# A change to a kernel

A Trainium2 kernel in raw Bass. Each change is traced through the code before it is run; then its result is given, and at the end why.

## The inputs

From the reference program:

~~~python
D_MODEL = 1024
BATCH = 1
SEQ = 256
DEPTH = 2
CTX_LEN = 256
GRID_W = 64
N_MIXERS = 2
N_HEADS = 8
HEAD_DIM = 64
V_DIM = 2 * HEAD_DIM
QK_WIDTH = N_HEADS * 2 * HEAD_DIM
V_WIDTH = N_HEADS * V_DIM
ROPE_THETA = 10000.0
ROPE_PAIRS = HEAD_DIM // 4
N_FOURIER_GROUPS = 4
FOURIER_GROUP = D_MODEL // N_FOURIER_GROUPS
D_FF = 2816
N_MOD = 9
Q_BLOCK = 128
EPS = 1e-6
N_ATTN_LAYERS = (DEPTH + N_MIXERS - 1) // N_MIXERS
N_FOURIER_LAYERS = DEPTH // N_MIXERS
DEPTH_2 = 1
CHUNK = 64
SB_BLOCK = 128
SB_HEADS = 8
SB_HEAD_DIM = 64
SB_WIDTH = SB_HEADS * SB_HEAD_DIM
RET_HEADS = 8
RET_QK_DIM = 64
RET_V_DIM = 128
RET_QK_WIDTH = RET_HEADS * RET_QK_DIM
RET_V_WIDTH = RET_HEADS * RET_V_DIM
IN_COLS = 3 * SB_WIDTH + 2 * RET_QK_WIDTH + 2 * RET_V_WIDTH
N_BRANCHES = 2
ROPE_BASE = 10000.0
N_GROUPS = 4
EXPERTS_PER_GROUP = 4
N_EXPERTS = N_GROUPS * EXPERTS_PER_GROUP
TOP_K_IN_GROUP = 2
D_FF_EXPERT = 512
_drawn_inputs = setup_inputs
def setup_inputs(seed=0):
    out = dict(first_inputs(seed))
    for name, value in second_inputs(seed + 1).items():
        if name != "x":
            out[name + "_2"] = value
    return out
def setup_inputs(seed=0):
    import zlib
    import numpy as np
    out = dict(_drawn_inputs(seed))
    spreads = {}
    factors = {'attn_q_g': 3.68,
     'attn_k_g': 4.026,
     'attn_lam_q1': 3.816,
     'attn_lam_k1': 5.071,
     'attn_lam_q2': 3.929,
     'attn_lam_k2': 8.0,
     'norm_mix_g_2': 2.679,
     'b_gate_2': 6.304,
     'ret_norm_g_2': 5.062,
     'norm_ffn_g_2': 3.184,
     'b_group_router_2': 4.149,
     'b_expert_router_2': 4.061,
     'norm_final_g_2': 2.841}
    for name, (base, spread) in spreads.items():
        noise = np.random.default_rng([zlib.crc32(name.encode()), seed]).standard_normal(out[name].shape)
        drawn = base * np.exp(spread * noise) if base else spread * noise
        out[name] = __import__('jax').numpy.asarray(drawn.astype(out[name].dtype))
    for name, factor in factors.items():
        out[name] = (out[name] * factor).astype(out[name].dtype)
    return out
~~~

## The kernel

This version passes the check below. Parts that the changes do not touch are left out, as marked.

~~~python
from contextlib import ExitStack
import numpy as np
import concourse.bass as bass
from concourse import mybir
F32 = mybir.dt.float32
F32R = mybir.dt.float32r
ALU = mybir.AluOpType
ACT = mybir.ActivationFunctionType
AX_X = mybir.AxisListType.X
P = 128
D = 1024
KD = D // P
SEQ = 256
# ... lines 14 to 19 left out
U = 4
HEADS = 8
# ... lines 22 to 26 left out
MOD_FIRST = 3 * D // MOD_W
# ... lines 28 to 46 left out
FOURIER_GROUPS = 4
# ... lines 48 to 65 left out
PAIR_DOWN = 2 * DOWN_SLABS
PAIRS = N_EXPERTS // 2
SMALL = 4
ROOT_MEAN = 1.0 / 32
assert ROOT_MEAN ** 2 * D == 1.0
MIX = 5
QUART = 6
QUARTER = P // 4
HALF = P // 2
MIX_FROM = 2 * P + HALF
XG_SLOTS = 4 * P
# ... lines 77 to 83 stand in the diff
TILES = 4
TILE = P // TILES
K_BATCHES = HEADS // TILES
K_SPREAD_BANK = ((5, 2, 3, 6), (7, 2, 3, 6))
EARLY_UNITS = 10
UNITS = 2 * HEADS
TURN_BANK = (6, 7, 4, 5)
Z_AT = (1, 9, 17, 26)
SOFT_AT = (2, 10, 19, 27)
SUM_AT = (5, 13, 22, 30)
# ... lines 94 to 100 stand in the diff
RG_AT = 44
RET_SUM_AT = 43
ROOT_AT = 43
SPREAD_AT = (45, 47)
RET_SCALE = {45: (0, 1), 46: (2, 3), 47: (4, 5), 48: (6, 7)}
RET_GATE_AT = 45
HEAD_BATCHES = HEADS // TILES
HEAD_PAIRS = HEADS // 2
RET_BESIDE = 6
DECAY_AT = RET_AT - 2 + 2 * U
DEC_W = SEQ + P
# ... lines 112 to 119 left out
CONST = {}
_at = 0
for _name, _n in (("ident", P), ("ones", P), ("row_sums", 2 * ROW_BATCH), ("quad_sums", ROW_TILES * ROW_BATCH), ("one_row", 44), ("first", 4), ("blk64", P), ("after", P),
                  ("half_sums", K_BATCHES * TILE), ("head_sums", HEAD_BATCHES * TILE), ("keep", DEC_W), ("cosA", SEQ), ("sinA", SEQ), ("cosB", SEQ), ("sinB", SEQ)):
# ... lines 124 to 137 left out
def make_constants():
# ... lines 139 to 151 left out
    before = (i[:, None] < i[None, :]).astype(np.float32)
# ... lines 153 to 169 left out
    put("cosA", np.cos(ang.astype(np.float64)))
    put("sinA", np.where((i % 64 < 32)[:, None], -1.0, 1.0) * np.sin(ang.astype(np.float64)))
    freq32 = (np.float32(10000.0) ** (-(np.arange(32, dtype=np.float32)) / 32)).astype(np.float32)
    ang = (t[None, :].astype(np.float32) * freq32[i % 32][:, None]).astype(np.float32)
    put("cosB", np.cos(ang.astype(np.float64)))
    put("sinB", np.where((i % 64 < 32)[:, None], -1.0, 1.0) * np.sin(ang.astype(np.float64)))
# ... lines 176 to 183 left out
    dft_d = np.concatenate([np.cos(a), np.sin(a), np.cos(angles(n, np.array([P]))), np.zeros((256, 1))], 1) / 16
    a = angles(n, np.arange(SPEC_W))
    dft_n = np.concatenate([np.cos(a), -np.sin(a)], 1) / 16
# ... lines 187 to 217 left out
def stream():
    def ffn(name):
        for t, size in enumerate(THIRDS):
# ... lines 221 to 233 left out
    yield "rq", 1, KD
    yield "sbv", 1, KD
    yield "rk", 1, KD
# ... lines 237 to 242 left out
def build(nc, t, out):
    ph = phases()
    names = [s[0] for s in stream()]
    def next_nk(name):
        i = names.index(name) + 1
        return ph[names[i]][2] if i < len(names) else 0
    with ExitStack() as ctx:
# ... lines 250 to 319 left out
        x_rstd = [sb(f"x_rstd{i}", 4 * BOTH, at=at) for i, at in enumerate((region, region + 4 * KD * BOTH))]
# ... lines 321 to 328 left out
        A = At(region)
        QKW = SEQ + BOTH
        qk = A("qk", HEADS * QKW)
# ... lines 332 to 335 left out
        k_turned = sb("k_turned", TILES * SEQ, at=rv_at)
# ... lines 337 to 346 left out
        tq = A("tq", QKW)
        tr = A("tr", QKW)
# ... lines 349 to 353 left out
        A = At(region)
# ... lines 355 to 361 left out
        A = At(region)
# ... lines 363 to 365 left out
        rq = A("rq", 4 * SEQ)
        rk = A("rk", 4 * SEQ)
# ... lines 368 to 378 left out
        A = At(region)
# ... lines 380 to 402 left out
        assert CONST["cosA"][0] + KD * P == N_CONST
        xg_mix = sb("xg_mix", KD * P, at=cst_at + 4 * CONST["cosA"][0])
        raw_more = sb("raw_more", U * SLOT, at=nhi_at)
        ps = ctx.enter_context(nc.psum_tensor("ps", [P, 8 * 512], F32))
        def bank(b, n=512, first=0, parts=slice(0, P)):
            return ps[parts, 512 * b + first:512 * b + first + n]
        rope_table = cst[:, CONST["cosA"][0]:CONST["cosA"][0] + 2 * SEQ]
# ... lines 410 to 414 left out
        evacuated = sem("evacuated")
# ... lines 416 to 439 left out
        head_shifted = in_x
        def times_shifted(n):
            return 32 + 16 * TILES * (n // TILES + 1)
        ret_shifted = in_x[0:2]
        def times_ret_shifted(j):
            return times_shifted(2 * HEADS - 1) + 2 * 16 * TILES * (j // 2 + 1)
        x_squared = sem("x_squared")
        in_vec = sem("in_vec")
        in_const = sem("in_const")
# ... lines 449 to 468 left out
        def tn(name, n=0):
            if name not in TINY:
                TINY[name] = (sum(w for _, w in TINY.values()), n)
# ... lines 472 to 526 left out
        split_no = {i: q for q, i in enumerate(SPLIT)}
# ... lines 528 to 570 left out
        def y_sent(b, n):
            return 2 * Y_ORDER.index(b) + n + 1
# ... lines 573 to 576 left out
        def const(name, cols_=None):
            at, n = CONST[name]
            return cst[:, at:at + (n if cols_ is None else cols_)]
# ... lines 580 to 604 left out
        def value_bank(n):
            return {UNITS - 4: 1, UNITS - 3: 4, UNITS - 2: 5}.get(n, 2)
# ... lines 607 to 610 left out
        def root_rows(h):
            return qk[:, h * QKW + SEQ:h * QKW + 2 * SEQ]
# ... lines 613 to 615 left out
        def q_pair(h):
            slot = (h + 2) % Q_RING
            return q_pairs[:, slot * 2 * SEQ:(slot + 1) * 2 * SEQ]
# ... lines 619 to 623 left out
        def turned_ret(j, i):
            return nt[:, (2 * (j % 2) + i) * SEQ:(2 * (j % 2) + i + 1) * SEQ]
        def tile_sums(h):
            return const("head_sums")[:, TILE * (h // TILES):TILE * (h // TILES + 1)]
# ... lines 628 to 676 left out
        def turned_tokens(x, g):
            at = g * BOTH + H_COLS.start
            return x[0:P - 1, at + SEQ:at:-1]
        def shift_column(rest):
            return nhi[:, :].rearrange("p (k n) -> p k n", k=KD)[:, :, BOTH + rest:BOTH + rest + 1]
        def shift_of(c, s):
            at = 72 * c + 24 * s
            return modc[:, at:at + KD].unsqueeze(2)
        S = {}
        def stage_sem(name):
            if name not in S:
# ... lines 688 to 694 stand in the diff
                     "rot_done", "z_done", "sp_done", "lk_done", "suf_done",
                     "arg_done", "w_exp", "sbo_done", "sb_hi", "sb_lo",
                     "rs_done", "rw_done", "ro_done", "ro_spread", "ro_sq", "ro_ss", "ro_var", "ro_rstd", "ro_full", "ro_hi", "ro_lo",
                     "gate_raw", "gate_done", "mix_full", "mix_hi", "mix_lo",
                     "xt_turned", "xt_sq", "xt_hi", "xt_lo", "rt_ps", "rt_max", "rt_onehot", "rt_counts",
                     "rt_order", "rt_place", "rt_exp", "rt_e2", "rt_weights", "ws_ps", "ws_ready", "sm_ps", "sm_done",
                     "g_ps", "g_hi", "g_lo", "m_silu", "m_hidden", "m_turned", "mh_hi_done", "mh_lo_done",
                     "yo_hi", "yo_lo", "sc_done", "x_added", "ys_added", "fin_out"):
            stage_sem(name)
        def vector_rows():
            pairs = []
# ... lines 706 to 708 left out
                              ("ret_norm", t["ret_norm_g_2"]), ("b_gate", t["b_gate_2"])):
                n = src.shape[0] * src.shape[1] // P
                pairs.append((vrow[VEC[name]:VEC[name] + n, 0:P], src.rearrange("a (k p) -> (a k) p", p=P)))
            for half in range(2):
                for name, src in (("q_g", t["attn_q_g"]), ("k_g", t["attn_k_g"])):
                    pairs.append((vrow[VEC[name]:VEC[name] + 1, 64 * half:64 * half + 64], src))
            pairs.append((vrow[VEC["sub_g"]:VEC["sub_g"] + 1, 0:P], t["attn_sub_g"]))
            for l in range(2):
                pairs.append((vrow[0:72, (1 + l) * P:(2 + l) * P], t["b_mod"][l, :].rearrange("(k p) -> k p", p=P)))
            return pairs
        beside0 = ph["rq"][0]
# ... lines 720 to 725 stand in the diff
                sp.dma_start(dst.rearrange("p (k n) -> p k n", k=KD), k128(t["w_mod"][l])[:, :, bass.ds(m * MOD_W, MOD_W)]).then_inc(landed_, 16)
            def slab(r, u, nk, src, first=False):
                if not first:
                    sp.wait_ge(lo_ready, U * (r - 1) + u + 1)
                sp.dma_start(raw[:, u * SLOT:u * SLOT + nk * P].rearrange("p (k n) -> p k n", k=nk), src).then_inc(landed[u], 16)
            def cols_of(w, c):
                return k128(w)[:, :, bass.ds(c * P, P)]
            def first_slab(u):
                slab(0, u, KD, cols_of(t["ffn1_w_gu"][0], u // 2 + (D_FF // P if u % 2 else 0)), first=True)
            def first_unit(m):
                mod_unit(0, UNIT_ORDER[m], mod_early[m][:, :], slot_landed[m])
            for i, src in enumerate((t["ctx"], t["x"])):
# ... lines 738 to 751 left out
            def shift_ret(j):
                sp.wait_ge(evacuated, U * ph["rk"][0] + j + 1)
                if j >= 2:
                    sp.wait_ge(S["rot_done"], 2 * (j - 1))
                for i, x in enumerate((rq, rk)):
                    shift(turned_ret(j, i), x[:, j * SEQ:(j + 1) * SEQ], ret_shifted[j % 2])
            def shifts_ret(name):
                def before(c):
                    T = beside_at(name) + c
                    if T in RET_SHIFT_AT:
                        shift_ret(RET_SHIFT_AT.index(T))
# ... lines 763 to 800 left out
            def late_units(js):
                for j in js:
# ... lines 803 to 806 left out
                    l, m, dst, landed_, _ = row_unit(MOD_FIRST + j)
                    mod_unit(l, m, dst[:, :], landed_)
            def ffn(name, w_gu, w_d, mods=False, ahead=None):
                at = 0
                for th, size in enumerate(THIRDS):
                    if ahead:
                        ahead(th)
                    r0, rounds, _ = ph[f"{name}.up{th}"]
# ... lines 815 to 830 left out
                    r0, rounds, _ = ph[f"{name}.down{th}"]
                    for i in range(rounds):
                        for u in range(U):
                            c = U * i + u
                            if mods and th == len(THIRDS) - 1:
                                late_units({KD - 2: (0, 1), KD - 1: (2, 3)}.get(c, ()))
# ... lines 837 to 841 left out
            def plain(name, w, c0, nk=KD, after=None, before=None):
                r0, rounds, _ = ph[name]
                for i in range(rounds):
                    for u in range(U):
                        c = c0 + U * i + u
                        if before:
                            before(U * i + u)
                        slab(r0 + i, u, nk, k128(w)[:, :, c * P:(c + 1) * P])
                        if after:
                            after(U * i + u)
            w = t["attn_w_qkv"][0]
            def late_loads(c):
                late_units({1: (4,), 2: (5,), 3: (6, 7)}.get(c, ()))
                if c == 3:
                    sp.wait_ge(mod_summed, QUADS)
                    sp.dma_start(cst[:, N_CONST_FIRST:N_CONST], t["consts"][:, N_CONST_FIRST:]).then_inc(in_const, 16)
                    sp.dma_start(head_rows[:, :], t["head_rows"]).then_inc(in_const, 16)
            def shift_k(h):
                sp.wait_ge(evacuated, U * ph["k"][0] + h + 1)
                if h >= TILES:
                    sp.wait_ge(S["qk_roped"], h - TILES + 1)
                g = h % TILES
                shift(k_turned[:, g * SEQ:(g + 1) * SEQ], qk[:, h * QKW + 2 * SEQ:(h + 1) * QKW], head_shifted[g])
            def shift_q(h):
                sp.wait_ge(evacuated, U * ph["q"][0] + h + 1)
                pair = q_pair(h)
                shift(pair[:, SEQ:2 * SEQ], pair[:, 0:SEQ], head_shifted[(HEADS + h) % TILES])
            plain("k", w, KD, after=late_loads)
            plain("q", w, 0, before=shift_k)
            sp.wait_ge(evacuated, 4 * ph["k"][0])
            sp.wait_ge(mod_first_done, len(BATCH_BANK))
            for i, name in enumerate(("attn_lam_q1", "attn_lam_k1", "attn_lam_q2", "attn_lam_k2")):
                sp.dma_start(lamv[:, 64 * i:64 * i + 64], t[name][0:1, :].to_broadcast([P, 64])).then_inc(S["in_lam"], 16)
            sp.dma_start(half_rows[:, :], t["half_rows"]).then_inc(S["in_lam"], 16)
            plain("v", w, 2 * KD, before=shift_q)
            plain("wo", t["attn_w_o"][0], 0)
            def waves(th):
                if th == 1:
                    sp.wait_ge(evacuated, 4 * ph["l0f2.up0"][0])
# ... lines 881 to 889 left out
            for name, c0 in (("sbq", 0), ("sbk", 4), ("rq", 12), ("sbv", 8), ("rk", 16), ("rv", 20)):
# ... lines 891 to 930 left out
            def up_load(t_, c, b):
                w = expert_rows(t["w_exp_gate_2"] if c < 4 else t["w_exp_up_2"], t_, b)
                if t_ == b == 0 and c < 2:
                    for j, half_landed in enumerate((slot_landed[c], landed[0] if c else S["in_dft"])):
# ... lines 935 to 966 left out
        @block.scalar
        def _(act):
            link_at = [0]
            def link(ins):
                link_at[0] += 1
                ins.then_inc(act_link, 1)
                act.wait_ge(act_link, link_at[0])
# ... lines 974 to 978 left out
            def plain(name, side=None, squares=None, mods=None, late=None, ahead=None):
                r0, rounds, nk = ph[name]
                def body(i, last):
                    for u in range(U):
                        if mods is not None:
                            if i == u == 0:
                                mod_scale(r0 - mods, 0, r0 - mods)
                            if U * i + u + 1 < U * rounds:
                                mod_scale(r0 - mods + i + (u + 1) // U, (u + 1) % U, r0 - mods + i)
                        if squares and i == 0 and u == 0:
                            nc.scalar.activation(rootc[:, :], epsc[:, :], ACT.Sqrt)
                        n_k = next_nk(name) if last else nk
                        final = squares and last and u == U - 1
                        if ahead:
                            ahead(U * i + u)
                        if n_k and not final:
                            split_hi(i + (r0 + 1), u, n_k)
                        if squares:
                            square(squares[0], squares[1], U * i + u, U * (r0 + i) + u + 1)
                        if late:
                            late_hi(late, U * i + u)
                        if n_k and final:
                            split_hi(i + (r0 + 1), u, n_k)
                        if side:
                            side(U * i + u)
                if side or ahead or squares or mods is not None:
                    for i in range(rounds):
                        body(i, i == rounds - 1)
                else:
                    run(act, rounds, body)
# ... lines 1009 to 1053 left out
            def ffn(name, T, squares=None, mods=False, late=None, norm=None):
                for th, size in enumerate(THIRDS):
# ... lines 1056 to 1104 left out
            def norm_hi(s, T, shift, between=None):
                for k in range(KD):
# ... lines 1107 to 1109 left out
                    for j, (b, at) in enumerate(zip(shift(k), (T - SEQ, 0))):
# ... lines 1111 to 1119 left out
            act.dma_start(cst[:, 0:N_CONST_FIRST], t["consts"][:, 0:N_CONST_FIRST]).then_inc(in_const, 16)
            for dst, src in vector_rows():
                act.dma_start(dst, src).then_inc(in_vec, 16)
            for i, junk in enumerate((sq, nt, sg, hf)):
# ... lines 1124 to 1133 left out
            def first_hi(k):
                if k in BATCH_FIRST:
                    act.wait_ge(first_gain, BATCH_FIRST.index(k) + 1)
# ... lines 1137 to 1165 left out
            def k_square(h):
                act.wait_ge(S["k_copied"], h + 1)
# ... lines 1168 to 1171 left out
            def q_square(h):
# ... lines 1173 to 1176 left out
                if 2 <= h < Q_RING:
                    act.wait_ge(S["qk_roped"], 2 * (h + 1))
                if h >= Q_RING:
                    act.wait_ge(S["qk_roped"], HEADS + h - Q_RING + 1)
                nc.scalar.activation(q_pair(h)[:, 0:SEQ], bank(h % U, SEQ), ACT.Copy, scale=col("q_g")).then_inc(evacuated, 1)
            def k_root():
                act.wait_ge(S["qk_var"], 2)
                nc.scalar.activation(tq[:, 0:BOTH], tr[:, 0:BOTH], ACT.Sqrt).then_inc(S["qk_rstd"], 1)
            def q_root():
                act.wait_ge(S["qk_var"], 4)
                nc.scalar.activation(tq[:, BOTH:BOTH + 4 * HEADS], tr[:, BOTH:BOTH + 4 * HEADS], ACT.Sqrt, scale=1.0 / 64).then_inc(S["qk_rstd"], 1)
# ... lines 1188 to 1205 left out
            act.wait_ge(S["qk_rstd"], 2)
            def exps(n):
                act.wait_ge(S["max_done"], n + 1)
                if n >= 2:
                    act.wait_ge(S["at_done"], n - 1)
                for c in range(2):
                    ti = 2 * (n % 2) + c
                    nc.scalar.activation(ee[:, ti * BOTH:(ti + 1) * BOTH], bank(4 + ti), ACT.Exp, bias=mx[:, ti:ti + 1],
                                         scale=q_scale(n)[:, c:c + 1], accum_out=rsum[:, ti:ti + 1]).then_inc(S["exp_done"], 1)
# ... lines 1215 to 1221 left out
            def o_square(n):
                act.wait_ge(S["o_copied"], n + 1)
                h, q = n // 2, n % 2
                nc.scalar.activation(qk[:, h * QKW + q * P:h * QKW + (q + 1) * P], unit_tokens(n), ACT.Square, accum_out=tr[:, n:n + 1]).then_inc(S["on_sq"], 1)
# ... lines 1226 to 1295 left out
            def beside(T):
# ... lines 1297 to 1300 left out
                for c in range(4):
                    if T == Z_AT[c]:
# ... lines 1303 to 1307 left out
                        nc.scalar.activation(wk(0), wk(1), ACT.Ln, bias=const("ones", 1)).then_inc(S["sp_done"], 1)
# ... lines 1309 to 1311 left out
                for p in range(HEAD_PAIRS):
# ... lines 1313 to 1336 left out
            for name in ("rq", "sbv", "rk", "rv", "gates", "sbout", "rg"):
# ... lines 1338 to 1377 left out
            def hidden_hi(t_, blocks):
                for b in blocks:
                    act.wait_ge(S["m_turned"], blocks_before(t_) + turn_order(t_).index(b) + 1)
                    turned = turned_of(b).rearrange("p (q n) -> p q n", q=4) if b == QUART else turned_of(b)
                    nc.scalar.activation(mh_of(0, t_, b), turned, ACT.Copy).then_inc(S["mh_hi_done"], 1)
# ... lines 1383 to 1461 left out
        @block.vector
        def _(dve):
            link_at = [0]
            def link(ins):
                link_at[0] += 1
                ins.then_inc(dve_link, 1)
                dve.wait_ge(dve_link, link_at[0])
# ... lines 1469 to 1483 left out
            def plain(name, evac, mods=None, side=None, squares=None, late=None, first=None):
                r0, rounds, nk = ph[name]
                def body(i, last):
                    for u in range(U):
                        if mods is not None:
                            mod_job(i + r0 - mods, u)
                        dve.wait_ge(slab_done, U * i + (U * r0 + u + 1))
                        evac(u, U * i + u)
                        if late and U * i + u:
                            late_lo(late, U * i + u - 1)
                        if squares and U * i + u >= 2:
                            add_square(squares[0], squares[1], U * i + u - 1)
                        if first:
                            first(U * i + u)
                        n_k = next_nk(name) if last else nk
                        if n_k and not (squares and last and u == U - 1):
                            split_lo(i + (r0 + 1), u, n_k)
                        if side:
                            side(U * i + u)
                if mods is not None or side or squares or first:
                    for i in range(rounds):
                        body(i, i == rounds - 1)
                else:
                    run(dve, rounds, body)
# ... lines 1508 to 1518 left out
            def late_split(name):
                r0, rounds, _ = ph[name]
# ... lines 1521 to 1585 left out
            def finish_lo(s, k):
                gain, _ = fin_columns(s, k)
# ... lines 1588 to 1590 left out
            def hidden_pair_late(r, p, h, late_h, j, split0, split1, scaled, gated):
                x2 = nt[:, p * BOTH:(p + 1) * BOTH]
                f = hf[:, p * BOTH:p * BOTH + SEQ]
                pair = ps[:, 2 * p * 512:2 * (p + 1) * 512].rearrange("p (b n) -> p b n", b=2)
                dve.wait_ge(slab_done, U * r + 2 * p + 2)
                v.reduce_sum(bcol[:, 2 * p:2 * p + 2], pair[:, :, SEQ:SEQ + SHIFT_COLS], AX_X)
                v.tensor_tensor(x2.rearrange("p (b n) -> p b n", b=2), pair[:, :, 0:SEQ], rstd[:, 0:SEQ].unsqueeze(1).to_broadcast([P, 2, SEQ]),
# ... lines 1598 to 1612 left out
            def ffn(name, T, gate, squares, mods=False, late=None, norm=None):
                for th, size in enumerate(THIRDS):
# ... lines 1615 to 1667 left out
            def add_to_x(T, gate):
                def evac(u, c):
                    g = gate(c)
                    for i, (col_, at) in enumerate(zip(g, (T - SEQ, 0))):
# ... lines 1672 to 1682 left out
            def norm_apply(s, T, gain, shift, root):
                def lo_of(k):
                    for j, (b, at) in enumerate(zip(shift(k), (T - SEQ, 0))):
# ... lines 1686 to 1719 left out
            def take_mod(sets, l, b0, b1, last=True):
                for i, (k, cond) in enumerate(sets):
# ... lines 1722 to 1727 left out
            def gain_cols(sets, l, s, signal=None):
                for i, (k, _) in enumerate(sets):
# ... lines 1730 to 1738 left out
            def gate_cols(sets, s):
                for k, _ in sets:
# ... lines 1741 to 1758 left out
            for i in range(4):
                v.tensor_scalar(sqsum[:, i * P:(i + 1) * P], const("ident"), rstd[:, i:i + 1], None, ALU.mult).then_inc(x_made, 1)
# ... lines 1761 to 1831 left out
                dve.wait_ge(mod_copied, 5)
                gate_cols(XC, 0)
                link(v.memset(rstd[:, :], 0.0))
            ffn("l0f1", BOTH, gates_of((0, 1), 0), 1, mods=True)
            norm_var(1, P)
            dve.wait_ge(x_products, 11)
            norm_apply(1, BOTH, mod_gain((0, 1), 1), mod_shift((0, 1), 1), bank(4))
            late_split("l0f1.down2")
            def keep(dst_of, width):
                def evac(u, c):
                    v.tensor_copy(dst_of(c), bank(u, width)).then_inc(evacuated, 1)
# ... lines 1843 to 1863 stand in the diff
            for s in range(3):
                gain_cols(((2, 0),), 1, s)
                gate_cols(((2, 0),), s)
            def k_inverse():
                dve.wait_ge(S["qk_summed"], K_BATCHES)
                v.tensor_scalar(tq[:, 0:BOTH], bank(5), 1.0 / 64, EPS, ALU.mult, ALU.add).then_inc(S["qk_var"], 1)
                dve.wait_ge(S["qk_var"], 1)
                v.reciprocal(tr[:, 0:BOTH], tq[:, 0:BOTH]).then_inc(S["qk_var"], 1)
            def q_inverse():
                x = slice(BOTH, BOTH + 4 * HEADS)
                dve.wait_ge(S["qk_summed"], K_BATCHES + HEADS)
# ... lines 1875 to 1891 stand in the diff
                dve.wait_ge(S["qk_ss"], h + 1)
                dve.wait_ge(S["qk_roped"], h + 1)
                v.tensor_tensor(keys, keys, bank(b), ALU.mult).then_inc(S["qk_done"], 1)
# ... lines 1895 to 1907 stand in the diff
                split_lo(ph["v"][0] + c // 2 + 1, 2 * (c % 2) + u, KD)
            def lambdas():
                dve.wait_ge(S["lam"], 2)
                link(v.tensor_tensor(lams[:, 4:5], lams[:, 3:4], lams[:, 2:3], ALU.subtract))
                link(v.tensor_scalar(lams[:, 5:6], lams[:, 4:5], -LAM_INIT, None, ALU.add))
                link(v.tensor_scalar(gqk[:, 0:1], col("sub_g"), 1.0 - LAM_INIT, None, ALU.mult))
            def rows_max(n):
                dve.wait_ge(S["s_done"], n + 1)
                if n >= 2:
                    dve.wait_ge(S["exp_done"], 2 * n - 2)
                b = score_bank(n)
                link(v.reduce_max(unit_cols(gqk4, n), ps[:, 512 * b:512 * (b + 2)].rearrange("p (c n) -> p c n", c=2), AX_X))
                v.scalar_tensor_tensor(out=unit_cols(mx, n), in0=unit_cols(gqk4, n), scalar=-1.0, in1=q_scale(n), op0=ALU.mult, op1=ALU.mult).then_inc(S["max_done"], 1)
            def weights(n):
                q = n % 2
                dve.wait_ge(S["exp_done"], 2 * n + 2)
# ... lines 1924 to 1937 left out
            def o_diag(h):
                dve.wait_ge(S["on_rstd"], 1 if 2 * h < EARLY_UNITS else 2)
                v.tensor_tensor(root_rows(h).rearrange("p (q n) -> p q n", q=2), const("ident").unsqueeze(1).to_broadcast([P, 2, P]),
# ... lines 1941 to 1946 left out
            dve.wait_ge(S["qk_rstd"], 2)
# ... lines 1948 to 2046 left out
            keep2 = const("keep").unsqueeze(1).to_broadcast([P, 2, DEC_W])
            def beside(T):
                for c in range(4):
                    if T == SBO_LO_AT[c]:
                        dve.wait_ge(S["sb_hi"], c + 1)
                        v.tensor_tensor(chunk(nlo, c, part=X_COLS), bank(6, SEQ), chunk(nhi, c, part=X_COLS).bitcast(F32), ALU.subtract).then_inc(S["sb_lo"], 1)
                for c in range(4):
                    if T == SOFT_AT[c]:
                        dve.wait_ge(S["sp_done"], c + 1)
                        link(v.tensor_scalar(wk3(2), two(4), 0.125, None, ALU.mult))
                        link(v.scalar_tensor_tensor(out=wk(3), in0=wk(2), scalar=0.0, in1=wk(0), op0=ALU.max, op1=ALU.add))
                        v.tensor_tensor(wk3(4), wk3(3), keep2, ALU.mult).then_inc(S["lk_done"], 1)
                        link(v.tensor_tensor(wk(2), wk(2), wk(3), ALU.subtract))
                    if T == SUM_AT[c]:
                        dve.wait_ge(S["suf_done"], c + 1)
                        v.tensor_tensor(wk3(1), wk3(2), two(6), ALU.subtract).then_inc(S["arg_done"], 1)
# ... lines 2063 to 2077 stand in the diff
                        v.tensor_copy(yr[:, 2 * p * SEQ:2 * (p + 1) * SEQ], bank(6 + p % 2)).then_inc(S["ro_full"], 1)
                    if T == RET_AT + 2 * p:
                        dve.wait_ge(S["rs_done"], p + 1)
                        dve.wait_ge(S[f"in_dec{p % 2}"], 16 * (p // 2 + 1))
                        if p >= 2:
                            dve.wait_ge(S["ro_done"], p - 1)
                        v.scalar_tensor_tensor(out=wk3(p % 2), in0=two(4), scalar=0.125, in1=pair_decay(p).rearrange("p (a n) -> p a n", a=2),
                                               op0=ALU.mult, op1=ALU.mult).then_inc(S["rw_done"], 1)
                if T == ROOT_AT:
                    dve.wait_ge(S["ro_ss"], 1)
                    v.tensor_scalar(nt[:, 0:SEQ], bank(6, SEQ), 1.0 / P, EPS, ALU.mult, ALU.add).then_inc(S["ro_var"], 1)
                    dve.wait_ge(S["ro_var"], 1)
                    v.reciprocal(rv_[:, 0:SEQ], nt[:, 0:SEQ]).then_inc(S["ro_var"], 1)
                for h in RET_SCALE.get(T, ()):
# ... lines 2092 to 2120 left out
            plain("rq", scaled_chunks_of(rq), side=beside_phase("rq"))
            rows_pairs("sbv", rows_of(sbv, 512), side=rows_side("sbv"))
            plain("rk", chunks_of(rk), side=beside_phase("rk"))
# ... lines 2124 to 2178 left out
            first4 = const("first").unsqueeze(1).to_broadcast([P, 4, 4])
# ... lines 2180 to 2213 left out
            v.scalar_tensor_tensor(out=key, in0=counts, scalar=8.0, in1=const("first"), op0=ALU.mult, op1=ALU.add)
# ... lines 2215 to 2355 left out
            def hidden(t_, blocks, used):
                dve.wait_ge(moe_used, used)
                for b in blocks:
# ... lines 2359 to 2362 left out
                    dve.wait_ge(S["m_silu"], blocks_before(t_) + silu_order(t_).index(b) + 1)
                    j = 5 * b + turn_of(t_, int(b in (SMALL, QUART)))
                    v.scalar_tensor_tensor(out=hf_of(b), in0=up_of(b), scalar=wslot[:, j:j + 1], in1=sg_of(b), op0=ALU.mult, op1=ALU.mult).then_inc(S["m_hidden"], 1)
            def hidden_lo(t_, blocks):
                for b in blocks:
                    if b in (SMALL, MIX, QUART):
                        continue
                    dve.wait_ge(S["mh_hi_done"], blocks_before(t_) + turn_order(t_).index(b) + 1)
# ... lines 2371 to 2442 left out
        @block.tensor
        def _(pe):
# ... lines 2445 to 2456 left out
            def slab(r, u, nk, T, xh, xl, part, first=False, wide_chunk=None):
# ... lines 2458 to 2460 left out
                for j, k in enumerate([*range(k0, nk), *range(k0)]):
# ... lines 2462 to 2480 left out
            def rows_pairs(name, T, side=None):
                r0, rounds, _ = ph[name]
# ... lines 2483 to 2519 left out
            def plain(name, T=SEQ, xh=nhi, xl=nlo, part=None, squares=None, chunk_ready=None, side=None, first=0, wide=None, hi_chunk=None):
                r0, rounds, nk = ph[name]
                def body(i, first=False):
                    for u in range(U):
                        if chunk_ready and first and u < 2:
                            if u == 0 and hi_chunk:
                                first_pair_high(r0, nk, T, xh, xl, part or tok(T), hi_chunk, chunk_ready)
                            elif u == 0:
                                first_pair(r0, nk, T, xh, xl, part or tok(T), chunk_ready)
                        else:
                            slab(i + r0, u, nk, T, xh, xl, part or tok(T), wide_chunk=wide.get(U * i + u) if wide else None)
                        if side:
                            side(U * i + u)
                if side:
                    for i in range(rounds):
                        body(i, i == 0)
                elif chunk_ready:
                    body(0, True)
                    rounds_of(1, rounds, body)
                else:
                    rounds_of(first, rounds, body)
                if squares:
                    norm_sum(*squares)
            def unit_rows(m):
# ... lines 2544 to 2546 left out
                _, _, w, landed_, at = row_unit(m)
# ... lines 2548 to 2557 left out
            def job_rows(r):
# ... lines 2559 to 2563 left out
                for j in range(ROW_TILES):
                    slot = r % 2 * U + j
                    ins = pe.matmul(bank(BATCH_BANK[batch], MOD_W, 0, slice(32 * j, 32 * j + 32)), const("one_row")[:, ROW_BATCH - 1 - q:ROW_BATCH + 31 - q],
                                    macc[:, slot * MOD_W:(slot + 1) * MOD_W], start=(q == 0), stop=last)
                ins.then_inc(mod_summed, 1)
            def turn(batch):
                pe.wait_ge(mod_rows_copied, batch + 1)
                copied = {1: 1, 2: 2, 3: 3, 4: 4, 5: 5, 7: 7}.get(batch)
# ... lines 2572 to 2574 left out
                for b in range(2):
                    if not rows:
                        l, m, _, _, _ = row_unit(batch_units(batch)[0])
# ... lines 2578 to 2585 left out
                    ins = pe.matmul(o, row_buffer(batch)[:, b * P:(b + 1) * P], const("quad_sums" if rows else "row_sums", n), start=True, stop=True)
# ... lines 2587 to 2597 left out
            def ffn(name, T, norm, mods=False, squares=None):
# ... lines 2599 to 2601 left out
                for th, size in enumerate(THIRDS):
# ... lines 2603 to 2637 left out
            def norm_sum(s, T):
                pe.wait_ge(sq_used, (KD - 1) * s)
                pe.matmul(bank(4, T), const("ones"), sqsum[:, 0:T], start=True, stop=False)
                pe.wait_ge(sq_ready, KD * s)
                last = (KD - 1) % 2 * BOTH
                pe.matmul(bank(4, T), const("ones"), sq[:, last:last + T], start=False, stop=True).then_inc(sq_summed, 1)
# ... lines 2644 to 2651 left out
            pe.wait_ge(in_const, 16)
            for i in range(8):
# ... lines 2654 to 2658 left out
                for k in range(4):
                    at = tc * D + (4 * half + k) * P
                    ins = pe.transpose(bank(i % 4, P, k * P), xraw[:, at:at + P], const("ident"))
                ins.then_inc(x_products, 1)
            pe.wait_ge(in_vec, 16 * N_VEC_DMAS)
            pe.transpose(bank(6, N_VEC), vrow[0:N_VEC, 0:P], const("ident")[0:N_VEC, 0:N_VEC])
            for l in range(2):
                ins = pe.transpose(bank(6, 72, N_VEC + 72 * l), vrow[0:72, (1 + l) * P:(2 + l) * P], const("ident")[0:72, 0:72])
            ins.then_inc(x_products, 1)
            for i in range(4):
                pe.wait_ge(x_made, 8 + i + 1)
                ins = pe.matmul(bank(4, P, i * P), const("ones"), sqsum[:, i * P:(i + 1) * P], start=True, stop=True)
# ... lines 2671 to 2682 left out
            def idle_products(n):
                for _ in range(n):
                    pe.matmul(bank(3), const("ident"), chunk(xs, 0), start=True, stop=True)
# ... lines 2686 to 2732 left out
            def token_sums_of(x, start, stop):
                for g in range(TILES):
                    ins = pe.matmul(bank(4, P, 0, tile_of(g)), const("ones")[:, 0:TILE], x[:, g * P:(g + 1) * P], start=start, stop=stop)
# ... lines 2736 to 2745 left out
            pe.matmul(bank(4), const("ones"), rstd[:, :], start=True, stop=True).then_inc(x_products, 1)
            turn(LATE_ROWS)
            unit_rows(MOD_FIRST + ROW_BATCH)
            def k_sums(b):
                pe.wait_ge(evacuated, U * ph["k"][0] + TILES * (b + 1))
                w = const("half_sums")[:, b * TILE:(b + 1) * TILE]
# ... lines 2752 to 2754 left out
            def q_sums(h):
                pe.wait_ge(evacuated, U * ph["q"][0] + h + 1)
                g = h % TILES
                for q in range(2):
                    ins = pe.matmul(bank(4, 2, 2 * HEADS * q + 2 * h), k_sq[:, g * BOTH + q * P:g * BOTH + (q + 1) * P], const("half_sums")[:, 0:2], start=True, stop=True)
                ins.then_inc(S["qk_summed"], 1)
            def k_side(c):
                if c == 1:
                    turn(LATE_ROWS + 1)
                if c == TILES:
                    pe.wait_ge(in_const, 48)
                    k_sums(0)
# ... lines 2767 to 2772 left out
            plain("k", BOTH, wide_hi, wide_lo, chunk_ready=k_chunk, side=k_side, hi_chunk=k_chunk_hi)
# ... lines 2774 to 2779 left out
            def k_spread(b):
                if b == 0:
                    pe.wait_ge(evacuated, U * ph["v"][0])
                    pe.wait_ge(S["in_lam"], 80)
                    pe.wait_ge(S["qk_rstd"], 1)
                else:
                    pe.wait_ge(S["qk_done"], TILES)
                for g in range(TILES):
                    part = slice(g * TILE, (g + 1) * TILE)
                    pe.matmul(bank(K_SPREAD_BANK[b][g], BOTH), half_rows[part, b * P:(b + 1) * P], tq[part, 0:BOTH], start=True, stop=True).then_inc(S["qk_ss"], 1)
# ... lines 2790 to 2806 left out
                if part and b == 1:
                    ins.then_inc(S["v_done"], 1)
                if part and b == 3:
                    ins.then_inc(slab_done, 2)
            for i in range(V_FIRST - 1):
                value_half(i)
                if i == 0:
                    q_sums(HEADS - 1)
                if i % 2:
                    k_spread(i // 2)
            def scores(n):
                h, q = n // 2, n % 2
# ... lines 2819 to 2824 stand in the diff
                    s = slice(64 * c, 64 * c + 64)
                    ins = pe.matmul(bank(score_bank(n) + c), qk[s, h * QKW + q * P:h * QKW + (q + 1) * P], qk[s, h * QKW + SEQ:(h + 1) * QKW],
                                    start=True, stop=True)
                ins.then_inc(S["s_done"], 1)
            def turn(n):
                q = n % 2
                pe.wait_ge(S["a_done"], n + 1)
                if n == UNITS - 2:
                    pe.wait_ge(evacuated, U * v0 + U * 2)
                elif n:
                    pe.wait_ge(S["at_copied"], n if n < UNITS - 1 else n - 1)
                for kc in range(4):
                    ins = pe.transpose(bank(weight_bank(n), P, kc * P), ee[:, 2 * q * BOTH + kc * P:2 * q * BOTH + (kc + 1) * P], const("ident"))
# ... lines 2838 to 2912 left out
            def token_sums():
                pe.wait_ge(sq_ready, KD * FOURIER_NORM)
                pe.wait_ge(sq_used, (KD - 1) * FOURIER_NORM)
                for tc in range(2):
                    o, last = bank(4, 1, 510 + tc), (KD - 1) % 2 * BOTH + tc * P
                    pe.matmul(o, sqsum[:, tc * P:(tc + 1) * P], const("ones", 1), start=True, stop=False)
                    ins = pe.matmul(o, sq[:, last:last + P], const("ones", 1), start=False, stop=True)
# ... lines 2920 to 2957 left out
            def f_chunk(k):
                if k == FOURIER_GROUPS:
                    pe.wait_ge(S["in_dft"], 48)
                g, turned = k % FOURIER_GROUPS, k // FOURIER_GROUPS
                pe.wait_ge(S["f_hi"], 2 * g + 1 + turned)
                pe.wait_ge(S["f_lo"], FOURIER_GROUPS + 2 * g + 1 + turned)
# ... lines 2964 to 2971 left out
            def beside(T):
                for c in range(4):
                    if T == SBO_AT[c]:
                        pe.wait_ge(S["lk_done"], 2 * c + 2)
                        if c == 0:
                            pe.wait_ge(evacuated, U * ph["rk"][0])
# ... lines 2978 to 2984 left out
                for c in range(4):
                    if T == Z_AT[c]:
                        if c == 0:
                            pe.wait_ge(evacuated, U * ph["rq"][0])
# ... lines 2989 to 2993 left out
                    if T == SUM_AT[c]:
# ... lines 2995 to 2997 left out
                        for j in range(2):
                            m = wk(4)[:, j * DEC_W:(j + 1) * DEC_W]
                            pe.matmul(bank(6 + j, SEQ), const("after"), m[:, 0:SEQ], start=True, stop=False)
                            pe.matmul(bank(6 + j, P, P), const("ones"), m[:, SEQ:DEC_W], start=False, stop=True)
                            ins = pe.matmul(bank(6 + j, P, SEQ), const("after"), m[:, SEQ:DEC_W], start=True, stop=True)
                        ins.then_inc(S["suf_done"], 1)
                for p in range(HEAD_PAIRS):
# ... lines 3005 to 3016 left out
                    if T == RET_AT + 2 * p:
                        if p == 0:
                            pe.wait_ge(S["rot_done"], 8)
                        else:
                            pe.wait_ge(S["rw_done"], p)
                        for j in range(2):
                            ins = pair_scores(4 + j, rk, rq, j, p)
                        ins.then_inc(S["rs_done"], 1)
                if T == RET_SUM_AT:
                    pe.wait_ge(S["ro_sq"], HEAD_PAIRS)
# ... lines 3027 to 3042 left out
            plain("rq", part=X_COLS, side=beside_phase("rq"), wide={2: 0})
            pe.wait_ge(nlo_ready, splits_before(7) + KD)
            rows_pairs("sbv", SEQ, side=rows_side("sbv"))
            plain("rk", part=normal, side=beside_phase("rk"), wide={0: 4, 2: 4})
# ... lines 3047 to 3052 left out
            def chunk_rows(k):
# ... lines 3054 to 3060 left out
                for h in range(2):
                    ins = pe.transpose(turned_pair(q)[:, k % 2, h], x[:, h * P:(h + 1) * P], const("ident"))
# ... lines 3063 to 3071 left out
            def idle(n, b):
                for _ in range(n):
                    pe.matmul(bank(b, SEQ), const("ident"), chunk(xs, 0, part=X_COLS), start=True, stop=True)
# ... lines 3075 to 3077 left out
            before, ones = const("keep", P), const("ones")
# ... lines 3079 to 3083 left out
            def gather(k, first):
# ... lines 3085 to 3092 left out
                for j, u in enumerate((uhi, ulo)):
# ... lines 3094 to 3097 left out
            def turn_places():
                pe.wait_ge(S["rt_place"], 4)
                pe.wait_ge(S["g_lo"], KD - 1)
                for b in range(5):
                    for h in range(2):
                        ins = pe.transpose(ps[:, 4 * 512 + b * SEQ + h * P:4 * 512 + b * SEQ + (h + 1) * P], pmat[:, h * SLOTS + b * P:h * SLOTS + (b + 1) * P].bitcast(F32), const("ident"))
# ... lines 3104 to 3112 left out
            def up_slab(t_, c, b_):
# ... lines 3114 to 3120 left out
                def high_pair(b, j):
                    o, xh, xl, w, first, _ = operands(b, j)
                    pe.matmul(o, xh, h_[:, w], start=first, stop=False)
                    pe.matmul(o, xl, h_[:, w], start=False, stop=False)
                def low_product(b, j):
                    o, xh, _, w, _, last = operands(b, j)
# ... lines 3127 to 3144 left out
                for b in blocks_in(t_, b_):
                    if 2 <= t_ < IN_GROUP + 2 and c == 0 and GATE_BANK[b] == Y_BANK[SMALL]:
                        pe.wait_ge(S["ys_added"], t_ - 1)
                    if c == 4 and b == 1:
                        pe.wait_ge(S["m_silu"], blocks_before(t_) + silu_order(t_).index(0) + 1)
# ... lines 3150 to 3152 left out
            def up_small(t_, c):
                i = up_index(t_, c, 1)
                w = slab_whole(i)
                if c == 4:
                    pe.wait_ge(S["m_silu"], blocks_before(t_) + silu_order(t_).index(SMALL) + 1)
# ... lines 3158 to 3209 left out
            def up_quarter(c):
                i = up_index(QUARTERED, c, 1)
                w = slab_whole(i)
                if c == 4:
                    pe.wait_ge(S["m_silu"], blocks_before(QUARTERED) + silu_order(QUARTERED).index(QUART) + 1)
# ... lines 3215 to 3228 left out
            def turn_hidden(t_, blocks):
                for b in blocks:
                    pe.wait_ge(S["m_hidden"], blocks_before(t_) + turn_order(t_).index(b) + 1)
                    for j in range({SMALL: 2, QUART: 1}.get(b, 4)):
                        ins = pe.transpose(turned_of(b)[:, j * P:(j + 1) * P], hf_of(b)[:, j * P:(j + 1) * P], const("ident"))
# ... lines 3234 to 3362 left out
~~~

## The check

Each version is built for the chip and then run in the instruction-level simulator with its race detector on. The run must end, and the outputs must be finite and agree with the reference within bounds. A version can fail by a data race, a semaphore race, a deadlock, NaN or inf, wrong values, a read of memory that it has not written, or a refusal by the build. The simulator fills memory that was never written with NaN and refuses most reads of bytes that still belong to an earlier tile.

## Change 1, to the kernel above

~~~diff
--- before.py
+++ after.py
@@ -77,7 +77,6 @@
 HALF_BLOCKS = 4 * 4 * 2
 V_FIRST = 6
 Q_RING = 4
-K_ROPE_AT = {3: (0,), 4: (1, 2), 5: (3, 4), 6: (5,), 7: (6,)}
 V_LATER = (2,) * 12 + (1, 1, 0, 0)
 KEEP_AT = {1: (0, 1), 3: (1, 0), 5: (1, 1), 7: (2, 0), 9: (2, 1), 11: (3, 0), 13: (3, 1)}
 V_SPLIT_AT = {1: (0, 0), 2: (0, 1), 5: (1, 0), 6: (1, 1), 9: (2, 0), 10: (2, 1), 14: (3, 0), 15: (3, 1)}
@@ -94,7 +93,6 @@
 WEIGHT_AT = (7, 15, 23, 31)
 SBO_AT = (9, 17, 25, 33)
 SBO_LO_AT = (10, 19, 26, 34)
-ROT_AT = (13, 15, 22, 24)
 RET_SHIFT_AT = (17, 18, 22, 24)
 RET_AT = 34
 GATE_AT = 32
@@ -688,7 +686,7 @@
                 S[name] = sem(name)
             return S[name]
         for name in ("lo_ahead", "in_lam", "v_done", "qk_summed", "in_dft", "in_dec0", "in_dec1", "ro_scaled", "in_router", "router_scaled",
-                     "k_copied", "qk_roped", "qk_ss", "qk_var", "qk_rstd", "qk_done", "s_done", "max_done", "exp_done",
+                     "k_copied", "rope_step", "qk_roped", "qk_ss", "qk_var", "qk_rstd", "qk_done", "s_done", "max_done", "exp_done",
                      "a_done", "at_done", "at_copied", "o_done", "o_copied", "lam",
                      "on_sq", "on_var", "on_rstd", "on_diag", "on_turned", "on_hi", "on_lo",
                      "xf_ready", "y_done", "y_copied", "f_done", "f_hi", "f_lo",
@@ -720,6 +718,33 @@
         def beside_at(name):
             return U * (ph[name][0] - beside0)
         block = ctx.enter_context(nc.Block())
+        @block.gpsimd
+        def _(pool):
+            g = nc.gpsimd
+            steps = [0]
+            def step(ins):
+                steps[0] += 1
+                ins.then_inc(S["rope_step"], 1)
+                pool.wait_ge(S["rope_step"], steps[0])
+            def rope_in_place(x, turned, sin, cos, done):
+                step(g.tensor_tensor(turned, turned, sin, ALU.mult))
+                step(g.tensor_tensor(x, x, cos, ALU.mult))
+                g.tensor_tensor(x, x, turned, ALU.add).then_inc(done, 1)
+            pool.wait_ge(in_const, 48)
+            for h in range(HEADS):
+                pool.wait_ge(evacuated, U * ph["k"][0] + h + 1)
+                pool.wait_ge(head_shifted[h % TILES], times_shifted(h))
+                rope_in_place(qk[:, h * QKW + 2 * SEQ:(h + 1) * QKW], k_turned[:, (h % TILES) * SEQ:(h % TILES + 1) * SEQ],
+                              const("sinA"), const("cosA"), S["qk_roped"])
+            for h in range(HEADS):
+                pair = q_pair(h)
+                pool.wait_ge(head_shifted[(HEADS + h) % TILES], times_shifted(HEADS + h))
+                step(g.tensor_tensor(pair, pair, rope_table, ALU.mult))
+                g.tensor_tensor(qk[:, h * QKW:h * QKW + SEQ], pair[:, 0:SEQ], pair[:, SEQ:2 * SEQ], ALU.add).then_inc(S["qk_roped"], 1)
+            for j in range(HEAD_PAIRS):
+                pool.wait_ge(ret_shifted[j % 2], times_ret_shifted(j))
+                for i, x in enumerate((rq, rk)):
+                    rope_in_place(x[:, j * SEQ:(j + 1) * SEQ], turned_ret(j, i), const("sinB"), const("cosB"), S["rot_done"])
         @block.sync
         def _(sp):
             def mod_unit(l, m, dst, landed_):
@@ -1843,21 +1868,7 @@
                 return evac
             def keep_k(u, h):
                 v.tensor_scalar(qk[:, h * QKW + SEQ:(h + 1) * QKW], bank(u), col("k_g"), None, ALU.mult).then_inc(S["k_copied"], 1)
-            def k_rope(h):
-                kx = qk[:, h * QKW + 2 * SEQ:(h + 1) * QKW]
-                g = h % TILES
-                turned = k_turned[:, g * SEQ:(g + 1) * SEQ]
-                dve.wait_ge(evacuated, U * ph["k"][0] + h + 1)
-                dve.wait_ge(head_shifted[g], times_shifted(h))
-                v.tensor_tensor(turned, turned, const("sinA"), ALU.mult)
-                link(v.tensor_tensor(kx, kx, const("cosA"), ALU.mult))
-                v.tensor_tensor(kx, kx, turned, ALU.add).then_inc(S["qk_roped"], 1)
-            def k_side(c):
-                if c == TILES - 1:
-                    dve.wait_ge(in_const, 48)
-                for h in K_ROPE_AT.get(c, ()):
-                    k_rope(h)
-            plain("k", keep_k, side=k_side)
+            plain("k", keep_k)
             dve.wait_ge(mod_first_done, len(BATCH_BANK))
             take_mod(((2, 0),), 1, 0, 72)
             dve.wait_ge(mod_copied, 8)
@@ -1875,17 +1886,9 @@
                 v.tensor_scalar(tq[:, x], bank(4, 4 * HEADS), 1.0 / 64, EPS, ALU.mult, ALU.add).then_inc(S["qk_var"], 1)
                 dve.wait_ge(S["qk_var"], 3)
                 v.reciprocal(tr[:, x], tq[:, x]).then_inc(S["qk_var"], 1)
-            def q_rope(h):
-                pair = q_pair(h)
-                dve.wait_ge(head_shifted[(HEADS + h) % TILES], times_shifted(HEADS + h))
-                link(v.tensor_tensor(pair, pair, rope_table, ALU.mult))
-                v.tensor_tensor(qk[:, h * QKW:h * QKW + SEQ], pair[:, 0:SEQ], pair[:, SEQ:2 * SEQ], ALU.add).then_inc(S["qk_roped"], 1)
             def q_side(c):
                 if c == 0:
                     k_inverse()
-                    k_rope(HEADS - 1)
-                else:
-                    q_rope(c - 1)
             def k_head(h):
                 keys = qk[:, h * QKW + SEQ:(h + 1) * QKW]
                 b = K_SPREAD_BANK[h // TILES][h % TILES]
@@ -1895,13 +1898,11 @@
             plain("q", lambda u, c: None, side=lambda c: q_side(c) if c < HEADS - 1 else None)
             for h in range(TILES):
                 k_head(h)
-            q_rope(HEADS - 2)
             q_inverse()
             dve.wait_ge(S["in_lam"], 80)
             lam2 = lamv[:, :].rearrange("p (a b n) -> p a b n", a=2, b=2)
             link(v.tensor_tensor(lamt[:, :].rearrange("p (a n) -> p a n", a=2), lam2[:, :, 0, :], lam2[:, :, 1, :], ALU.mult))
             v.reduce_sum(lams[:, 0:2], lamt[:, :].rearrange("p (a n) -> p a n", a=2), AX_X).then_inc(S["lam"], 1)
-            q_rope(HEADS - 1)
             k_head(TILES)
             k_head(HEADS - 1)
             def split_after(c, u):
@@ -2063,15 +2064,6 @@
                     if T == WEIGHT_AT[c]:
                         dve.wait_ge(S["w_exp"], c + 1)
                         v.tensor_tensor(wk3(3), wk3(0), keep2, ALU.mult).then_inc(S["lk_done"], 1)
-                if T in ROT_AT:
-                    j = ROT_AT.index(T)
-                    for i, x in enumerate((rq, rk)):
-                        x, turned = x[:, j * SEQ:(j + 1) * SEQ], turned_ret(j, i)
-                        if i == 0:
-                            dve.wait_ge(ret_shifted[j % 2], times_ret_shifted(j))
-                        v.tensor_tensor(turned, turned, const("sinB"), ALU.mult)
-                        link(v.tensor_tensor(x, x, const("cosB"), ALU.mult))
-                        v.tensor_tensor(x, x, turned, ALU.add).then_inc(S["rot_done"], 1)
                 for p in range(HEAD_PAIRS):
                     if T == RET_AT + 2 * p + 1:
                         dve.wait_ge(S["ro_done"], p + 1)
@@ -2819,6 +2811,7 @@
                 if n == 0:
                     pe.wait_ge(S["qk_var"], 3)
                 pe.wait_ge(S["qk_done"], (TILES, TILES + 2)[n] if n < 2 else HEADS)
+                pe.wait_ge(S["qk_roped"], HEADS + h + 1)
                 if n >= 2:
                     pe.wait_ge(S["exp_done"], 2 * n - 2)
                 for c in range(2):
~~~

### Trace

1. The hunks in order.
- `K_ROPE_AT` and `ROT_AT` go; `RET_SHIFT_AT` stays.
- Semaphore `rope_step` is added.
- A GpSimd block is added. It uses `qk`, `k_turned`, `q_pair`, `rq`, `rk`, `turned_ret` (in `nt`) and the rope tables. It waits on `in_const`, `evacuated`, `head_shifted` and `ret_shifted`, and increments `qk_roped` and `rot_done`.
- Vector loses `k_rope`, `k_side` with its `in_const` wait, `q_rope`, and the rotation in `beside`.
- `scores(n)` gains a wait on `qk_roped` for `HEADS + h + 1`.

2. Are the operands legal on GpSimd? Every operand is an SBUF slice: `qk`, `k_turned`, `q_pairs`, `cst`, `rq`, `rk`, `nt`. None is `ps`, which the Trainium skill (PSUM page) bars from GpSimd. `q_pair(h)` and `rope_table` are both 2*SEQ = 512 wide, and the other operands are 256 wide. `rope_step` is in the name tuple, and its only printed users are `step`'s increment and wait. Legal.

3. Are the instructions ordered within one rope? `step` waits for the sine product and then the cosine product before the add, with counts 1, 2, 3 and so on. The last add has no wait, but the next head uses other columns. Slot reuse of `k_turned` goes through sync: `shift_k(4)` waits `qk_roped` >= 1, which comes from the add of head 0. Closed.

4. Are the inputs complete for key head h? Pool waits `evacuated` U*ph_k+h+1 and then `head_shifted[h % TILES]` at `times_shifted(h)`. The shift DMA itself follows the same `evacuated` value. `in_const` >= 48 covers the three constant loads of 16 each. Data for key heads is ordered, provided each count on `head_shifted` means what it says; step 7 tests that.

5. Vector lost its own `in_const` wait. Does it still follow the later constants? `q_side(0)` calls `k_inverse`, which waits `qk_summed` = K_BATCHES = 2. Tensor's `k_side` waits `in_const` 48 before `k_sums(0)`. The later `k_head` also waits `qk_roped`, behind Pool's `in_const` wait. Closed by `pe.wait_ge(in_const, 48)`.

6. Does the query ring hold? `q_pair(0)` is slot 2, `q_pair(1)` slot 3, `q_pair(2)` slot 0, `q_pair(3)` slot 1. Scalar waits `qk_roped` 6 at h=2 and 8 at h=3, then HEADS+1 = 9 at h=4, up to 12 at h=7. These count Pool adds in program order: eight keys, then queries. At h=4 slot 2 is free after query 0. The data is guarded. Heads 0 and 1 have no printed wait on `qk_roped`, which matters next.

7. Shared semaphores: `head_shifted = in_x`, with `times_shifted(n) = 32 + 16*TILES*(n//TILES+1)`. The counts on `in_x[0]` are key 0: 96, key 4: 160, query 0: 224, query 4: 288. Each shift therefore adds 64. Can query 0's increments land while Pool still has its wait for 160 pending?
- Key 0 to key 4: `shift_k(4)` waits `qk_roped` 1, so Pool has passed 96. Closed.
- Query 0 to query 4: `shift_q(4)` waits `evacuated` for query 4, which Scalar gives only after `qk_roped` 9. Pool has then passed 224. Closed.
- Key 4 to query 0: `shift_q(0)` prints only `sp.wait_ge(evacuated, U * ph["q"][0] + h + 1)`. Sync's previous Pool-related wait is in `shift_k(7)`: `qk_roped` >= 7-4+1 = 4, so only keys 0 to 3 are roped. Pool's wait for key 4 need not have passed.

8. Does another chain close key 4? `shift_q(0)` needs Scalar's `q_square(0)`, which has no printed `qk_roped` wait below h=2 (four of its lines are left out). Sync's slab waits are on `lo_ready`, from Vector's `split_lo`. Before the change these did the ordering: query slab 7 waits for the low split of query slab 3, made at key chunk 7, and Vector had run `k_rope(4)` at chunk 5, since `K_ROPE_AT` has `5: (3, 4)`. With the rope on Pool, `lo_ready` says nothing about Pool. The waits between `plain("q"...)` and `plain("v"...)` are on `evacuated` and `mod_first_done`. `k_inverse` waits `qk_summed`, which needs only `evacuated` and constants. No printed line orders Pool's wait for 160 before the increments of `shift_q(0)`.

9. The neighbours on this ring.
- `shift_q(1)` on `in_x[1]` follows key 5 with no printed `qk_roped` 6 in front: the same gap. In the old code the next slab's `lo_ready` covered it.
- `shift_q(2)` follows `q_square(2)`, which waits `qk_roped` 6, but key 6 is Pool's seventh rope. Its wait may be pending: the same gap.
- `shift_q(3)` follows `qk_roped` 8, so key 7 is done. Closed.

The consequence is concrete. The Trainium skill (DMA page) warns that when DMAs in flight share a semaphore, early engine completions of the later one can fill the count the earlier one's waiter looks for. Key 4's wait for 160 could be met partly by query 0's increments. Timing probably keeps them apart, since a key chunk takes many matmuls and Pool's work per head is small, but nothing enforces it.

10. Retention rotation. `ret_shifted` is `in_x[0:2]`. `shift_ret(2)` waits `rot_done` 2, that is, both adds of j=0; `shift_ret(3)` waits 4. The switch from queries comes long after `scores` waits up to `qk_roped` 16. `x` is written before `shift_ret`'s `evacuated` wait, and Pool follows that DMA. Tensor's first retention scores wait `rot_done` 8. Vector's `nt` write at `ROOT_AT` waits `ro_ss`, downstream of those scores. Closed.

11. Scores. n=0 waits `qk_roped` 9, n=15 waits 16. Query data written by Pool to `qk[:, h*QKW:h*QKW+SEQ]` is complete. `k_head(h)` waits `qk_roped` h+1 before rewriting its keys. Both closed.

12. Is there a cycle? Pool needs key evacuation and the sync shifts; Scalar's query 2 needs key 5 roped. Sync reaches `shift_k(5)` before query slab 5, and that shift needs only key evacuation and `qk_roped` 2. No query evacuation is needed there. No deadlock is seen.

13. Weighing. Data order and legality hold. The fault is that removing the rope from Vector took away the `lo_ready` chain that separated key waits on `in_x[0..2]` from query shift increments. It is absent on every schedule as an ordering, and is first met at key 4 against query 0. The forecast is a semaphore race. The doubt is the few left-out lines of `q_square` and whether the detector demands order where timing separates the counts.

Verdict before the run: it fails with a semaphore race (chance of passing: 23 in 100).

### Result

The version failed with a semaphore race.

~~~text
SemaphoreRace: SP (I-758) increments semaphore 123:slot_landed8 from 160 to 176 and is not ordered after Pool (I-201)'s wait for it >= 160, which can be met by SP (I-720) (incremented it to 112), SP (I-721) (incremented it to 128), SP (I-722) (incremented it to 144), SP (I-723) (incremented it to 160) and also by SP (I-721) (incremented it to 128), SP (I-722) (incremented it to 144), SP (I-723) (incremented it to 160) and this update: on hardware the wait may pass after either.
~~~

## Trying a fix

Steps 7 to 9 found it: on slot_landed8, SP I-720 to I-723 are key 4's shift (112 to 160), Pool I-201 its wait, SP I-758 query 0's first increment. Each `shift_q(h)` must follow the rope of combined head TILES+h, hence `qk_roped` >= TILES+h+1; this also covers queries 1 and 2.

~~~diff
--- before.py
+++ after.py
@@ -889,4 +889,5 @@
                 shift(k_turned[:, g * SEQ:(g + 1) * SEQ], qk[:, h * QKW + 2 * SEQ:(h + 1) * QKW], head_shifted[g])
             def shift_q(h):
+                sp.wait_ge(S["qk_roped"], TILES + h + 1)
                 sp.wait_ge(evacuated, U * ph["q"][0] + h + 1)
                 pair = q_pair(h)
~~~

Pool increments `qk_roped` only after its shift wait for that head, so counts 5 to 12 put every query shift behind the previous waiter on its semaphore. All key shifts are issued before the first query shift, and query h needs only head h-4 for h of 4 or more, so no cycle appears. The main risk is a second race hidden by the first, in left-out lines that relied on Vector's rope order. Chance of passing: 83 in 100.

The patched version passed the check.

The run confirms that the added wait removes the reported race and exposes no other; the patched version was not run on a chip. The patch cures the fault. For `h` from 3 up, older waits already gave the order. Sync may now wait for Pool before query shifts 0 to 2. "must follow the rope" is too strict: following Pool's shift wait for that head, or the increments which that wait counts, would be enough. That the pair is key 4 and query 0 is only likely: the message names `slot_landed8`, and keys 4 to 7 all wait for 160.

## Why change 1 failed

Where DMAs share a semaphore, a DMA's increment that a wait did not count must be ordered after that wait, or after the increments that the wait counted. Here nothing ordered the query shift after Pool's wait or after the increments that it counted. The rule is shown by the message. The Trainium skill's DMA page agrees: DMAs in flight that share a semaphore can fill an earlier one's count.

Before the change, the low splits that Vector made after its key ropes gave sync that order through `lo_ready`. A chip could rope stale `k_turned`, though timing makes it improbable; not run.

The trace in hindsight. Steps 7 and 8 decided it, and they hold: the counts 96, 160, 224 and 288 recompute as stated, and `qk_roped` is proven only to 4 before the first query shift. Step 8 rested partly on four left-out lines of `q_square`; the reported race shows that they add no ordering for the reported pair. The result also settles step 13's doubt: timing does not satisfy the detector. The message reports one pair, so it does not show each gap of step 9; the patched version closes those as well, with waits for 6 and 7.

To carry over. When work moves to another engine while its DMA semaphore is reused by later transfers, check that each later increment still follows the moved wait, or the increments which that wait counts, since ordering may have come through an unrelated semaphore the old engine raised afterwards.
